# A change to a kernel

A Trainium2 kernel in Tile for eight cores. Each change is traced through the code before it is run; then its result is given, and at the end why.

## The inputs

From the reference program:

~~~python
D_MODEL = 1024
BATCH = 1
SEQ = 256
DEPTH = 2
CHUNK = 64
MIX_WIDTH = D_MODEL
N_MIXERS = 4
GROUP_WIDTH = MIX_WIDTH // N_MIXERS
POOL_WINDOWS = (2, 4, 8, 16)
POOL_GROUP = GROUP_WIDTH // len(POOL_WINDOWS)
SGU_HEADS = 4
SGU_BLOCK = 128
SGU_HEAD_DIM = GROUP_WIDTH // SGU_HEADS
LRU_BLOCKS = 4
LRU_BLOCK_DIM = GROUP_WIDTH // LRU_BLOCKS
CONV_WIDTH = 4
LRU_C = 8.0
HGRN_HEADS = 4
HGRN_HEAD_DIM = GROUP_WIDTH // HGRN_HEADS
N_IN_SLICES = 9
IN_WIDTH = N_IN_SLICES * GROUP_WIDTH
D_FF = 7 * D_MODEL // 2
N_EXPERTS = 8
TOP_K = 2
N_DENSE = (DEPTH + 1) // 2
N_MOE = DEPTH // 2
EPS = 1e-6
MIN_FORGET = 1e-30
kernel_name = 'hybrid_stream_block'
~~~

The reference program's inputs, by name, type and shape, before any split over the cores:

~~~text
x: bfloat16 [1, 256, 1024]
c: bfloat16 [1, 1024]
w_mod: bfloat16 [2, 1024, 6144]
b_mod: bfloat16 [2, 6144]
norm_mix: bfloat16 [2, 1024]
norm_ffn: bfloat16 [2, 1024]
norm_final: bfloat16 [1024]
w_in: bfloat16 [2, 1024, 2304]
w_out: bfloat16 [2, 1024, 1024]
pool_w: bfloat16 [2, 4, 64, 64]
pool_scale: bfloat16 [2, 256]
pool_out_norm: bfloat16 [2, 256]
sgu_ws: bfloat16 [2, 4, 128, 128]
sgu_b: bfloat16 [2, 4, 128]
sgu_out_norm: bfloat16 [2, 256]
conv_w: bfloat16 [2, 4, 256]
conv_b: bfloat16 [2, 256]
lru_wa: bfloat16 [2, 4, 64, 64]
lru_ba: bfloat16 [2, 256]
lru_wx: bfloat16 [2, 4, 64, 64]
lru_bx: bfloat16 [2, 256]
lru_lambda: bfloat16 [2, 256]
lru_out_norm: bfloat16 [2, 256]
hgrn_gamma: bfloat16 [2, 256]
hgrn_out_norm: bfloat16 [2, 256]
ffn_w1: bfloat16 [1, 1024, 3584]
ffn_w3: bfloat16 [1, 1024, 3584]
ffn_w2: bfloat16 [1, 3584, 1024]
router_w: bfloat16 [1, 1024, 8]
router_b: bfloat16 [1, 8]
moe_w1: bfloat16 [1, 8, 1024, 3584]
moe_w3: bfloat16 [1, 8, 1024, 3584]
moe_w2: bfloat16 [1, 8, 3584, 1024]
~~~

## The kernel

This version passes the check below. Lines that stand in the diff are not repeated here, as marked.

~~~python
import numpy as np
import ml_dtypes
import concourse.bass as bass
import concourse.tile as tile
from concourse import mybir
BF = mybir.dt.bfloat16
F32 = mybir.dt.float32
AF = mybir.ActivationFunctionType
OP = mybir.AluOpType
G8 = [list(range(8))]
H4 = ("core_a", "core_b")
A8 = ("core_a", "core_b", "hbm")
EPS = 1e-6
def input_shard_spec():
    return {
        "w_mod": (None, None, A8),
        "b_mod": (None, A8),
        "w_out": (None, None, A8),
        "pool_w": (None, H4, None, None),
        "pool_scale": (None, H4),
        "sgu_ws": (None, H4, None, None),
        "sgu_b": (None, H4, None),
        "conv_w": (None, None, H4),
        "conv_b": (None, H4),
        "lru_wa": (None, H4, None, None),
        "lru_ba": (None, H4),
        "lru_wx": (None, H4, None, None),
        "lru_bx": (None, H4),
        "lru_lambda": (None, H4),
        "hgrn_gamma": (None, H4),
        "ffn_w1": (None, None, A8),
        "ffn_w3": (None, None, A8),
        "ffn_w2": (None, A8, None),
        "moe_w1": (None, A8, None, None),
        "moe_w3": (None, A8, None, None),
        "moe_w2": (None, A8, None, None),
    }
def _tables():
    bf = ml_dtypes.bfloat16
    ident = np.eye(128, dtype=np.float32)
    pool = np.zeros((4, 128, 2, 256), np.float32)
    for g, win in enumerate((2, 4, 8, 16)):
        for t in range(256):
            n = min(t + 1, win)
            for s in range(t - n + 1, t + 1):
                pool[g, s % 128, s // 128, t] += 1.0 / n
            pool[g, t % 128, t // 128, t] -= 1.0
    s = np.arange(32)[:, None]
    t = np.arange(32)[None, :]
    m6 = np.zeros((128, 6, 32), np.float32)
    lv = [(s == t)]
    for L in (1, 2, 4, 8, 16):
        lv.append((s // (2 * L) == t // (2 * L)) & (s % (2 * L) < L) & (t % (2 * L) >= L))
    for i, m in enumerate(lv):
        m6[:, i, :] = np.tile(m.astype(np.float32), (4, 1))
    s = np.arange(128)[:, None]
    t = np.arange(128)[None, :]
    m2 = np.zeros((128, 2, 128), np.float32)
    for i, L in enumerate((32, 64)):
        m2[:, i, :] = (s // (2 * L) == t // (2 * L)) & (s % (2 * L) < L) & (t % (2 * L) >= L)
    qm = np.zeros((128, 4, 32), np.float32)
    for p in range(128):
        qm[p, p // 32, :] = 1.0
    tri = (s <= t).astype(np.float32)
    blk = (s // 64 == t // 64).astype(np.float32) / 256.0
    sel = np.zeros((128, 128), np.float32)
# ... lines 67 to 74 stand in the diff
    nc = tc.nc
    V, S, PE, GP, SP = nc.vector, nc.scalar, nc.tensor, nc.gpsimd, nc.sync
    out = outs[0]
    cnp, pnp = _tables()
# ... lines 79 to 85 stand in the diff
            return pool.tile(shape, dt, name=name, tag=name, **kw)
        S.preload_act_table_set("exp_and_others")
        sp_pid = SP.partition_id()
        sp_h = SP.snap(sp_pid // 2)
        v_pid = V.partition_id()
        v_h = V.snap(v_pid // 2)
        v_j = V.snap(v_pid % 2)
        xt = t_("xt", [128, 2, 1024], BF, cst)
        SP.dma_start(out=xt[:], in_=ins["x"][0].rearrange("(b p) d -> p b d", p=128))
        cw = cnp.shape[1]
        con = t_("con", [128, cw], BF, cst)
        S.dma_start(out=con[:], in_=ctab[:, :])
        o = 0
        ident = con[:, 0:128]; o = 128
        m6 = con[:, o:o + 192].rearrange("p (l t) -> p l t", l=6); o += 192
        m2 = con[:, o:o + 256].rearrange("p (l t) -> p l t", l=2); o += 256
        qm = con[:, o:o + 128].rearrange("p (q t) -> p q t", q=4); o += 128
# ... lines 103 to 136 stand in the diff
        def small(name, shape, src, eng, dt=BF):
            tl = t_(name, shape, dt, cst)
            eng.dma_start(out=tl[:], in_=src, allow_slow_non_contiguous=True) if False else eng.dma_start(out=tl[:], in_=src)
            return tl
        bmod = small("bmod", [128, 2, 6], ins["b_mod"][:, :].rearrange("l (m p) -> p l m", p=128), S)
        nmix = small("nmix", [128, 2, 8], ins["norm_mix"][:, :].rearrange("l (k p) -> p l k", p=128), S)
        nffn = small("nffn", [128, 2, 8], ins["norm_ffn"][:, :].rearrange("l (k p) -> p l k", p=128), S)
        nfin = small("nfin", [128, 8], ins["norm_final"][:].rearrange("(k p) -> p k", p=128), S)
        pw = small("pw", [64, 2, 64], ins["pool_w"][:, 0].rearrange("l i j -> i l j"), GP)
        psc = small("psc", [64, 2], ins["pool_scale"][:, :].rearrange("l c -> c l"), GP)
        ws = small("ws", [128, 2, 128], ins["sgu_ws"][:, 0].rearrange("l t s -> t l s"), GP)
        sgb = small("sgb", [1, 2, 128], ins["sgu_b"][:, 0:1].rearrange("l o t -> o l t"), GP)
        gain = t_("gain", [128, 2, 8], BF, cst)
        for m, nme in enumerate(("pool_out_norm", "sgu_out_norm", "lru_out_norm", "hgrn_out_norm")):
            for l in range(2):
                GP.dma_start(out=gain[(m % 2) * 64:(m % 2) * 64 + 64, l, m // 2::2],
                             in_=ins[nme][l].rearrange("(h q) -> q h", q=64))
        cvw = t_("cvw", [64, 2, 4], BF, cst)
        for l in range(2):
            GP.dma_start(out=cvw[:, l, :], in_=ins["conv_w"][l].rearrange("k c -> c k"))
        cvb = t_("cvb", [128, 2], BF, cst)
        for hf in range(2):
            GP.dma_start(out=cvb[hf * 64:hf * 64 + 64, :], in_=ins["conv_b"][:, :].rearrange("l c -> c l"))
        wax = t_("wax", [64, 2, 128], BF, cst)
        GP.dma_start(out=wax[:, :, 0:64], in_=ins["lru_wa"][:, 0].rearrange("l i j -> i l j"))
        GP.dma_start(out=wax[:, :, 64:128], in_=ins["lru_wx"][:, 0].rearrange("l i j -> i l j"))
        bax = t_("bax", [128, 2], BF, cst)
        GP.dma_start(out=bax[0:64, :], in_=ins["lru_ba"][:, :].rearrange("l c -> c l"))
        GP.dma_start(out=bax[64:128, :], in_=ins["lru_bx"][:, :].rearrange("l c -> c l"))
        lam = small("lam", [64, 2], ins["lru_lambda"][:, :].rearrange("l c -> c l"), GP)
        gam = small("gam", [64, 2], ins["hgrn_gamma"][:, :].rearrange("l c -> c l"), GP)
        rw = small("rw", [128, 8, 8], ins["router_w"][0].rearrange("(k p) e -> p k e", p=128), GP)
# ... lines 169 to 183 stand in the diff
        V.memset(onesk[:], 1.0 / 1024)
        ones64 = t_("ones64", [128, 64], BF, cst)
        V.memset(ones64[:], 1.0 / 64)
        xpad = t_("xpad", [64, 259], BF, cst)
        V.memset(xpad[:, 0:3], 0.0)
        RS1 = t_("RS1", [128, 256], BF, cst)
        V.memset(RS1[64:128, :], 1.0)
        onef = t_("onef", [128, 256], F32, cst)
        V.memset(onef[:], 1.0)
        def rsq(dst, src, tmp):
            S.activation(tmp, src, AF.Ln, bias=EPS)
            S.activation(dst, tmp, AF.Exp, scale=-0.5)
        def sil2(dst, th, x):
            V.scalar_tensor_tensor(dst, th, 1.0, x, OP.add, OP.mult)
        lamf = t_("lamf", [64, 2], F32, cst)
        V.tensor_copy(lamf[:], lam[:])
        la = t_("la", [64, 2], F32, cst)
        V.scalar_tensor_tensor(la[:], lamf[:], -1.0, lamf[:], OP.mult, OP.min)
        S.activation(la[:], la[:], AF.Exp)
        S.activation(la[:], la[:], AF.Ln, bias=1.0)
        V.tensor_scalar(lamf[:], lamf[:], 0.0, None, OP.min)
        c2 = t_("c2", [64, 2], F32, cst)
        V.tensor_sub(c2[:], lamf[:], la[:])
        V.tensor_scalar(c2[:], c2[:], 4.0, None, OP.mult)
        c16 = t_("c16", [64, 2], F32, cst)
        V.tensor_scalar(c16[:], c2[:], 2.0, None, OP.mult)
        baxh = t_("baxh", [128, 2], F32, cst)
        V.tensor_scalar(baxh[:], bax[:], 0.5, None, OP.mult)
        cvbf = t_("cvbf", [128, 2], F32, cst)
        V.tensor_copy(cvbf[:], cvb[:])
        pscf = t_("pscf", [64, 2], F32, cst)
        V.tensor_copy(pscf[:], psc[:])
        lbt = t_("lbt", [64, 1], F32, cst)
        V.tensor_sub(lbt[:], gam[:, 1:2], gam[:, 0:1])
        S.activation(lbt[:], lbt[:], AF.Tanh, scale=0.5)
        hc = t_("hc", [128, 4], F32, cst)
        V.tensor_scalar(hc[64:128, 0:1], lbt[:], -0.25, 0.25, OP.mult, OP.add)
        V.tensor_scalar(hc[64:128, 1:2], lbt[:], 0.25, 0.75, OP.mult, OP.add)
        V.tensor_scalar(hc[64:128, 2:3], lbt[:], 0.125, -0.125, OP.mult, OP.add)
        V.tensor_scalar(hc[64:128, 3:4], lbt[:], -0.125, 0.125, OP.mult, OP.add)
        cvwf = t_("cvwf", [64, 2, 4], F32, cst)
        V.tensor_copy(cvwf[:], cvw[:])
        cdg = t_("cdg", [64, 2, 4, 128], BF, cst)
        for l in range(2):
            for k in range(4):
                V.tensor_scalar(cdg[:, l, k, :], dup[0:64, :], cvwf[:, l, k:k + 1], None, OP.mult)
        wsT = t_("wsT", [128, 2, 128], BF, cst)
        for l in range(2):
            p_ = pp.tile([128, 1024], BF, name="psb", tag="ps")
            PE.transpose(p_[:, 0:128], ws[:, l, :], ident)
            V.tensor_mul(wsT[:, l, :], p_[:, 0:128], tri)
        xall = t_("xall", [128, 8, 256], BF, wk)
        for q in range(2):
            p_ = pp.tile([128, 1024], BF, name="psb", tag="ps")
            for kk in range(4):
                for b in range(2):
                    k = q * 4 + kk
                    PE.transpose(p_[:, kk * 256 + b * 128: kk * 256 + (b + 1) * 128], xt[:, b, k * 128:(k + 1) * 128], ident)
            V.tensor_copy(xall[:, q * 4:(q + 1) * 4, :], p_[:].rearrange("p (k t) -> p k t", k=4))
        xown = t_("xown", [128, 256], F32, cst)
        V.tensor_copy(xown[:], xall[:, bass.ds(v_pid, 1), :].rearrange("p o t -> p (o t)"))
        cps = pp.tile([128, 1024], BF, name="psb", tag="ps")
        PE.transpose(cps[:, 0:8], c8[:], ident[0:8, 0:8])
        cth = t_("cth", [128, 8], F32, cst)
        S.activation(cth[:], cps[:, 0:8], AF.Tanh, scale=0.5)
        cact = t_("cact", [128, 8], BF, cst)
        sil2(cact[:], cth[:], cps[:, 0:8])
        def collective(dst, src, repeat=None, rearrange=None, reduce=None):
            kw = dict(repeat=repeat) if repeat else (dict(rearrange=rearrange) if rearrange else dict(reduce=reduce, op=OP.add))
            with tc.collective(replica_groups=G8, shared_outs=[dst], shared_ins=[src] if reduce else [], sems=1) as cc:
                (r,) = cc.sems
                n = cc.remote_dma_broadcast_einops(dst, src, remote_sem=r, **kw)
                cc.wait_inc(r, n, acquire=[dst], acquire_for_writing=[src] if reduce else [])
        def do_mod(l, w):
            mp = ps()
            for m in range(6):
                for k in range(8):
                    PE.matmul(mp[:, m:m + 1], w[:, k, m * 128:(m + 1) * 128], cact[:, k:k + 1], start=(k == 0), stop=(k == 7))
            mo = t_(f"mo{l}", [128, 6], F32, cst)
            V.scalar_tensor_tensor(mo[:], mp[:, 0:6], 0.5, bmod[:, l, :], OP.mult, OP.add)
            mc = t_(f"mc{l}", [128, 8, 6], F32, cst)
            collective(mc[:], mo[:], repeat="R p m -> S p R m")
            mcf = mc[:].rearrange("p r m -> p (r m)")
            gc = t_(f"gc{l}", [128, 2, 8], F32, cst)
            V.scalar_tensor_tensor(gc[:, 0, :], mcf[:, 8:16], 1.0, nmix[:, l, :], OP.add, OP.mult)
# ... lines 269 to 283 stand in the diff
            for k in range(8):
                PE.matmul(p_[:, 0:256], onesk[:], sq[:, k, :], start=(k == 0), stop=(k == 7))
            r = t_("rstd", [128, 256], BF)
            rl = t_("rl", [128, 256])
            rsq(r[:], p_[:, 0:256], rl[:])
            return r
        def norm_h(src, gcol, shcol):
            r = rms_bcast(src, "n")
            h = t_("h", [128, 8, 256], BF)
            xr = t_("xr", [128, 8, 256], BF)
            for k in range(8):
                V.tensor_mul(xr[:, k, :], src[:, k, :], r[:])
                if k % 2 == 0:
                    S.activation(h[:, k, :], xr[:, k, :], AF.Identity, bias=shcol[:, k:k + 1], scale=gcol[:, k:k + 1])
                else:
                    V.tensor_scalar(h[:, k, :], xr[:, k, :], gcol[:, k:k + 1], shcol[:, k:k + 1], OP.mult, OP.add)
            return h
        def share_x():
            xs = t_("xs", [128, 256], BF)
            V.tensor_copy(xs[:], xown[:])
# ... lines 304 to 314 stand in the diff
                p_ = ps()
                for k in range(8):
                    PE.matmul(p_[:, 0:256], wf[:, k, i * 128:(i + 1) * 128], h[:, k, :], start=(k == 0), stop=(k == 7))
                return p_
            psC = feat(2)
            psB = feat(1)
            psT = []
            for b in range(2):
                p_ = ps()
                for k in range(8):
                    PE.matmul(p_[:, 0:384], h[:, k, b * 128:(b + 1) * 128], wtk[:, k, :], start=(k == 0), stop=(k == 7))
                psT.append(p_)
            psA = feat(0)
            y2 = t_("y2", [128, 2, 256], BF)
            tok = t_("tok", [128, 2, 128], BF)
            for b in range(2):
                S.copy(tok[:, b, :], psT[b][:, 256:384])
            S.preload_act_table_set("gelu_apprx_tanh_and_others")
            thC = t_("thC", [128, 256])
            S.activation(thC[:], psC[:, 0:256], AF.Tanh, scale=0.5)
            S.copy(xpad[:, 3:259], psB[0:64, 0:256])
            thg = t_("thg", [128, 256])
            S.activation(thg[64:128, :], psB[64:128, 0:256], AF.Tanh, scale=0.5)
            uu = t_("uu", [128, 256])
            S.activation(uu[:], psA[:, 0:256], AF.Gelu_apprx_tanh)
            vf = t_("vf", [128, 2, 256])
            for b in range(2):
                S.activation(vf[:, b, :], psT[b][:, 0:256], AF.Gelu_apprx_tanh)
            psX = ps()
            for k in range(4):
                PE.matmul(psX[:, 0:256], cdg[:, l, k, :], xpad[:, k:k + 256], start=(k == 0), stop=(k == 3))
            xc2 = t_("xc2", [128, 256])
            S.activation(xc2[64:128, :], psX[64:128, 0:256], AF.Identity, bias=cvbf[64:128, l:l + 1])
            xcb = t_("xcb", [64, 256], BF)
            V.tensor_scalar(xcb[:], psX[0:64, 0:256], cvbf[0:64, l:l + 1], None, OP.add)
            psG = ps()
            PE.matmul(psG[:, 0:256], wax[:, l, :], xcb[:], start=True, stop=True)
            thG = t_("thG", [128, 256])
            S.activation(thG[:], psG[:, 0:256], AF.Tanh, scale=0.5, bias=baxh[:, l:l + 1])
            S.preload_act_table_set("natural_log_exp_and_others")
            q2 = t_("q2", [64, 256])
            sil2(q2[:], thC[0:64, :], psC[0:64, 0:256])
            Fc = t_("Fc", [64, 256])
            kk = t_("kk", [64, 256])
            if l == 0:
                V.tensor_scalar(kk[:], thC[64:128, :], -0.25, 0.25, OP.mult, OP.add)
                V.tensor_scalar(Fc[:], thC[64:128, :], 0.5, 0.5, OP.mult, OP.add)
            else:
                V.tensor_scalar(Fc[:], thC[64:128, :], hc[64:128, 0:1], hc[64:128, 1:2], OP.mult, OP.add)
                V.tensor_scalar(kk[:], thC[64:128, :], hc[64:128, 2:3], hc[64:128, 3:4], OP.mult, OP.add)
            V.tensor_scalar(Fc[:], Fc[:], 1e-30, None, OP.max)
            Bc = t_("Bc", [64, 256])
# ... lines 367 to 374 stand in the diff
                for b in range(2):
                    for qd in range(4):
                        c0 = b * 128 + qd * 32
                        PE.matmul(pS[qd * 32:qd * 32 + 32, idx, b, :], lh[:, c0:c0 + 32], rh[:, c0:c0 + 32], start=True, stop=True)
            diag(0, kb, qb)
            ps2 = ps()
            p2 = ps2[:].rearrange("p (l b t) -> p l b t", l=2, b=2)
            ps3 = ps()
            L = 1
            idx = 1
            while L <= 128:
                QK = wk.tile([64, 256], BF, name="QK", tag="QK", bufs=3)
                def vw(tl):
                    return tl[:].rearrange("p (n s l) -> p n s l", s=2, l=L)
                nb = 128 // L
                V.tensor_mul(vw(QK)[:, :, 0, :], vw(kk)[:, :, 0, :], vw(Bc)[:, :, 0, :])
                V.tensor_mul(vw(QK)[:, :, 1, :], vw(q2)[:, :, 1, :], vw(Fc)[:, :, 1, :])
                if L < 128:
                    V.tensor_mul(vw(Bc)[:, :, 0, :], vw(Bc)[:, :, 0, :], vw(Fc)[:, :, 1, L - 1:L].to_broadcast([64, nb, L]))
                    V.tensor_mul(vw(Fc)[:, :, 1, :], vw(Fc)[:, :, 1, :], vw(Fc)[:, :, 0, L - 1:L].to_broadcast([64, nb, L]))
                if L <= 16:
                    diag(idx, QK, QK)
                elif L <= 64:
                    for b in range(2):
                        PE.matmul(p2[:, 0 if L == 32 else 1, b, :], QK[:, b * 128:(b + 1) * 128], QK[:, b * 128:(b + 1) * 128], start=True, stop=True)
                else:
                    PE.matmul(ps3[:, 0:128], QK[:, 0:128], QK[:, 128:256], start=True, stop=True)
                idx += 1
                L *= 2
            sm = t_("sm", [128, 6, 2, 32])
            V.tensor_mul(sm[:], pS, m6.unsqueeze(2).to_broadcast([128, 6, 2, 32]))
            sr = t_("sr", [128, 2, 32])
            V.tensor_reduce(sr[:], sm[:].rearrange("p l b t -> p b t l"), mybir.AxisListType.X, OP.add)
            Sd = t_("Sd", [128, 2, 4, 32], BF)
            for b in range(2):
# ... lines 410 to 415 stand in the diff
            for b in range(2):
                oo = psO[64:128, b * 128:(b + 1) * 128]
                vt = tok[:, b, 64:128]
                PE.matmul(oo, vt, s2[:, 0, b, :], start=True, stop=False)
                PE.matmul(oo, vt, s2[:, 1, b, :], start=False, stop=False)
                if b == 1:
                    PE.matmul(oo, tok[:, 0, 64:128], s3[:], start=False, stop=False)
                PE.matmul(oo, vt, Sd[:, b].rearrange("p q t -> p (q t)"), start=False, stop=True)
            sqo = t_("sqo", [128, 256], BF)
            S.activation(sqo[64:128, :], psO[64:128, 0:256], AF.Square)
            psN = ps()
            PE.matmul(psN[64:128, 0:256], ones64[64:128, :], sqo[64:128, :], start=True, stop=True)
            rso = t_("rso", [128, 256])
            rsq(rso[64:128, :], psN[64:128, 0:256], rso[64:128, :])
            sg = t_("sg", [128, 256])
# ... lines 431 to 470 stand in the diff
            collective(yg[:], ysd[:], repeat="R p t -> S p R t")
            sq = t_("sq", [128, 8, 256], BF)
            for r in range(8):
                if r % 2 == 0:
                    V.tensor_mul(sq[:, r, :], yg[:, r, :], yg[:, r, :])
                else:
                    S.activation(sq[:, r, :], yg[:, r, :], AF.Square)
            RS0 = t_("RS0", [128, 256], BF)
            for j in range(2):
                p_ = ps()
                for hh_ in range(4):
                    PE.matmul(p_[:, 0:256], blk, sq[:, 2 * hh_ + j, :], start=(hh_ == 0), stop=(hh_ == 3))
                if j == 0:
                    rl = t_("rl", [128, 256])
                    rsq(RS0[:], p_[:, 0:256], rl[:])
                else:
                    rl = t_("rl2", [64, 256])
                    rsq(RS1[0:64, :], p_[0:64, 0:256], rl[:])
            ys = t_("xr", [128, 8, 256], BF)
            psY = ps()
            for r in range(8):
                V.tensor_mul(ys[:, r, :], yg[:, r, :], (RS0 if r % 2 == 0 else RS1)[:])
                PE.matmul(psY[:, 0:256], wos[:, r, :], ys[:, r, :], start=(r == 0), stop=(r == 7))
            V.scalar_tensor_tensor(xown[:], psY[:, 0:256], go[:, 0:1], xown[:], OP.mult, OP.add)
            return share_x()
        def reduce_add(part, go):
            fo = t_("fo", [128, 256], BF)
# ... lines 498 to 509 stand in the diff
            for k in range(8):
                PE.matmul(p1[0:112, 0:256], f1[:, k, f * 112:(f + 1) * 112], h[:, k, :], start=(k == 0), stop=(k == 7))
            for k in range(8):
                PE.matmul(p3[0:112, 0:256], f3[:, k, f * 112:(f + 1) * 112], h[:, k, :], start=(k == 0), stop=(k == 7))
            s_ = wk.tile([128, 256], BF, name="sil", tag="sil", bufs=2)
            S.activation(s_[0:112, :], p1[0:112, 0:256], AF.Silu)
            V.tensor_mul(hid[:, f, :], p3[0:112, 0:256], s_[0:112, :])
        part = t_("yg", [128, 8, 256], BF)
        for d in range(8):
            p_ = ps()
            for f in range(4):
# ... lines 521 to 532 stand in the diff
            for k in range(8):
                PE.matmul(pl[:, 0:8], h[:, k, b * 128:(b + 1) * 128], rw[:, k, :], start=False, stop=(k == 7))
            lg = wk.tile([128, 8], F32, name="lg", tag="lg", bufs=2)
            V.tensor_copy(lg[:], pl[:, 0:8])
            mx = wk.tile([128, 8], F32, name="mx", tag="mx", bufs=2)
            V.max(mx[:], lg[:])
            lo = wk.tile([128, 4], F32, name="lo", tag="lo", bufs=2)
            V.tensor_copy(lo[:, 0:1], lg[:, bass.ds(v_pid, 1)])
            V.tensor_add(lo[:, 1:2], mx[:, 0:1], mx[:, 1:2])
# ... lines 542 to 581 stand in the diff
        nff = t_("nff", [128, 8], F32, cst)
        V.tensor_copy(nff[:], nfin[:])
        fin = t_("h", [128, 8, 256], BF)
        for k in range(8):
            V.scalar_tensor_tensor(fin[:, k, :], xa[:, k, :], nff[:, k:k + 1], r[:], OP.mult, OP.mult)
        ot = wk.tile([128, 2, 1024], BF, name="ot", tag="yg")
        for b in range(2):
            p_ = pp.tile([128, 1024], BF, name="psb", tag="ps")
            for k in range(8):
                PE.transpose(p_[:, k * 128:(k + 1) * 128], fin[:, k, b * 128:(b + 1) * 128], ident)
            (V.tensor_copy if b else S.copy)(ot[:, b, :], p_[:])
            SP.dma_start(out=out[0, b * 128:(b + 1) * 128, :], in_=ot[:, b, :])
~~~

## The check

Each version is built for the chip and then run in the instruction-level simulator with its race detector on. The run must end, and the outputs must be finite and agree with the reference within bounds. A version can fail by a data race, a semaphore race, a deadlock, NaN or inf, wrong values, a read of memory that it has not written, or a refusal by the build. The simulator fills memory that was never written with NaN and refuses most reads of bytes that still belong to an earlier tile. Tile gives a tile its slot at its first write; tiles of one tag take their slots in the order in which the code first writes them, while other ready work may be reordered; a deadlock over slots is found when the kernel is built. The race detector takes semaphore waits and drains, with what follows from them, as order. Queue order serves between TensorE's matmuls and transposes, except in the row-tile case below; on another engine it does not order a compute instruction's write after an earlier compute instruction's read, whatever the distance. It also counts as data races, when nothing orders them, two engines on one PSUM bank and 32-partition quadrant, reads included; two matmuls from different row tiles of one tiling mode into one bank and quadrant; and two Pool instructions in which different Q7 cores both read or both write the same 16 partitions, the cores being counted from each operand's start partition. A wait on an engine's compute instruction covers its earlier compute instructions. Most reads of SBUF or PSUM bytes last written under another tensor's name are refused, padding included.

## Change 1, to the kernel above

~~~diff
--- before.py
+++ after.py
@@ -67,8 +67,9 @@
     sel[np.arange(128), np.arange(128)] = 1.0
     dup = np.concatenate([np.eye(64), np.eye(64)], 1)
     dup = np.concatenate([dup, dup], 0)
+    iot = np.tile(np.arange(1, 257, dtype=np.float32)[None, :], (128, 1))
     consts = np.concatenate(
-        [ident, m6.reshape(128, -1), m2.reshape(128, -1), qm.reshape(128, -1), tri, blk, dup], axis=1
+        [ident, m6.reshape(128, -1), m2.reshape(128, -1), qm.reshape(128, -1), tri, blk, dup, iot], axis=1
     )
     return consts.astype(bf), pool.astype(bf)
 def kernel(tc, ins, outs):
@@ -79,7 +80,8 @@
     ctab = nc.inline_tensor(cnp, name="ctab")
     ptab = nc.inline_tensor(pnp, name="ptab")
     with tc.sbuf_pool(name="cst", bufs=1) as cst, tc.sbuf_pool(name="wk", bufs=1) as wk, \
-            tc.sbuf_pool(name="wt", bufs=1) as wp, tc.psum_pool(name="ps", bufs=8) as pp:
+            tc.sbuf_pool(name="wt", bufs=1) as wp, tc.psum_pool(name="ps", bufs=8) as pp, \
+            tc.manual_schedule(engines={mybir.EngineType.Activation}):
         def ps(p=128, n=256, dt=F32, name="ps"):
             return pp.tile([128, 512], F32, name=name, tag="ps")
         def t_(name, shape, dt=F32, pool=wk, **kw):
@@ -103,34 +105,43 @@
         tri = con[:, o:o + 128]; o += 128
         blk = con[:, o:o + 128]; o += 128
         dup = con[:, o:o + 128]; o += 128
+        iot = con[:, o:o + 256]; o += 256
         def wtile(name, shape, tag, bufs=1):
             return wp.tile(shape, BF, name=name, tag=tag, bufs=bufs)
-        wmod = []
+        gate = [None]
+        NB = 11
+        def ld(out_, in_):
+            d = SP.dma_start(out=out_, in_=in_)
+            if gate[0] is not None:
+                tc.add_manual_dep(d.ins, gate[0].ins.name,
+                                  mybir.DependencyInfo(mybir.DependencyClass.Sync, mybir.DependencyReason.DATA),
+                                  reason="pace the weight loads")
+            return d
         def load_mod(l):
             w = wtile(f"wm{l}", [128, 8, 768], "wm")
             v = ins["w_mod"][l].rearrange("(k p) n -> p k n", p=128)
             for q in range(2):
-                SP.dma_start(out=w[:, :, q * 384:(q + 1) * 384], in_=v[:, :, q * 384:(q + 1) * 384])
+                ld(w[:, :, q * 384:(q + 1) * 384], v[:, :, q * 384:(q + 1) * 384])
             return w
         c8 = t_("c8", [8, 128], BF, cst)
         S.dma_start(out=c8[:], in_=ins["c"][0].rearrange("(k p) -> k p", p=128))
         wm0 = load_mod(0)
         FS = {"pg": 4, "pu": 1, "px": 3, "dg": 8, "dq": 5, "dfz": 6}
         def load_win(l):
-            wf = wtile(f"wf{l}", [128, 8, 384], "wf", 2)
-            wtk = wtile(f"wtk{l}", [128, 8, 384], "wtk", 2)
+            wf = wtile(f"wf{l}", [128, 8, 384], "wf", 1)
+            wtk = wtile(f"wtk{l}", [128, 8, 384], "wtk", 1)
             v = ins["w_in"][l].rearrange("(k p) n -> p k n", p=128)
             for i, nme in ((4, "dq"), (5, "dfz"), (2, "px"), (3, "dg"), (0, "pg"), (1, "pu")):
-                SP.dma_start(out=wf[:, :, i * 64:(i + 1) * 64], in_=v[:, :, bass.ds(FS[nme] * 256 + sp_h * 64, 64)])
-            SP.dma_start(out=wtk[:, :, 0:256], in_=v[:, :, 512:768])
-            SP.dma_start(out=wtk[:, :, 256:320], in_=v[:, :, bass.ds(sp_h * 64, 64)])
-            SP.dma_start(out=wtk[:, :, 320:384], in_=v[:, :, bass.ds(7 * 256 + sp_h * 64, 64)])
+                ld(wf[:, :, i * 64:(i + 1) * 64], v[:, :, bass.ds(FS[nme] * 256 + sp_h * 64, 64)])
+            ld(wtk[:, :, 0:256], v[:, :, 512:768])
+            ld(wtk[:, :, 256:320], v[:, :, bass.ds(sp_h * 64, 64)])
+            ld(wtk[:, :, 320:384], v[:, :, bass.ds(7 * 256 + sp_h * 64, 64)])
             return wf, wtk
         def load_wout(l):
-            w = wtile(f"wo{l}", [128, 8, 128], "wo", 2)
+            w = wtile(f"wo{l}", [128, 8, 128], "wo", 1)
             v = ins["w_out"][l].rearrange("(m h q) n -> m q h n", m=4, q=64)
             for m in range(4):
-                SP.dma_start(out=w[(m % 2) * 64:(m % 2) * 64 + 64, m // 2::2, :], in_=v[m])
+                ld(w[(m % 2) * 64:(m % 2) * 64 + 64, m // 2::2, :], v[m])
             return w
         win0 = load_win(0)
         wo0 = load_wout(0)
@@ -169,15 +180,6 @@
         rb = small("rb", [1, 8], ins["router_b"][:, :], GP)
         pm = t_("pm", [128, 2, 256], BF, cst)
         SP.dma_start(out=pm[:], in_=ptab[bass.ds(sp_h, 1)].rearrange("o p b t -> p (o b) t"))
-        wm1 = load_mod(1)
-        f1 = wtile("f1", [128, 8, 448], "mw", 9)
-        f3 = wtile("f3", [128, 8, 448], "mw", 9)
-        f2 = wtile("f2", [112, 4, 1024], "mw", 9)
-        SP.dma_start(out=f1[:], in_=ins["ffn_w1"][0].rearrange("(k p) n -> p k n", p=128))
-        SP.dma_start(out=f3[:], in_=ins["ffn_w3"][0].rearrange("(k p) n -> p k n", p=128))
-        SP.dma_start(out=f2[:], in_=ins["ffn_w2"][0].rearrange("(f p) n -> p f n", p=112))
-        win1 = load_win(1)
-        wo1 = load_wout(1)
         ones = t_("ones", [128, 128], BF, cst)
         V.memset(ones[:], 1.0)
         onesk = t_("onesk", [128, 128], BF, cst)
@@ -269,15 +271,17 @@
             V.scalar_tensor_tensor(gc[:, 1, :], mcf[:, 32:40], 1.0, nffn[:, l, :], OP.add, OP.mult)
             go = t_(f"go{l}", [128, 2], F32, cst)
             V.tensor_copy(go[:, 0:1], mcf[:, bass.ds(v_pid + 16, 1)])
-            V.tensor_copy(go[:, 1:2], mcf[:, bass.ds(v_pid + 40, 1)])
-            return mcf, gc, go
+            gi = V.tensor_copy(go[:, 1:2], mcf[:, bass.ds(v_pid + 40, 1)])
+            return mcf, gc, go, gi
         mod = [None, None]
         mod[0] = do_mod(0, wm0)
         def rms_bcast(src, name):
             sq = t_("sq", [128, 8, 256], BF)
             for k in range(8):
                 if k % 2 == 0:
-                    V.tensor_mul(sq[:, k, :], src[:, k, :], src[:, k, :])
+                    i_ = V.tensor_mul(sq[:, k, :], src[:, k, :], src[:, k, :])
+                    if k == 0:
+                        gate[0] = i_
                 else:
                     S.activation(sq[:, k, :], src[:, k, :], AF.Square)
             p_ = ps()
@@ -304,11 +308,14 @@
             xa = t_("xall", [128, 8, 256], BF)
             collective(xa[:], xs[:], repeat="R p t -> S p R t")
             return xa
+        hook = [None]
         def mixers(l, xa, win, wo):
             wf, wtk = win
-            mcf, gc, go = mod[l]
+            mcf, gc, go, _ = mod[l]
             S.preload_act_table_set("natural_log_exp_and_others")
             h = norm_h(xa, gc[:, 0, :], mcf[:, 0:8])
+            if hook[0] is not None:
+                hook[0]()
             wos = t_("wos", [128, 8, 128], BF)
             V.tensor_mul(wos[:], wo[:], gain[:, l, :].unsqueeze(2).to_broadcast([128, 8, 128]))
             def feat(i):
@@ -367,8 +374,8 @@
             GP.memset(Bc[:], 1.0)
             qb = t_("qb", [64, 256], BF)
             kb = t_("kb", [64, 256], BF)
-            S.copy(qb[:], q2[:])
-            S.copy(kb[:], kk[:])
+            V.tensor_copy(qb[:], q2[:])
+            V.tensor_copy(kb[:], kk[:])
             psS = ps()
             pS = psS[:, 0:384].rearrange("p (l b t) -> p l b t", l=6, b=2)
             def diag(idx, lh, rh):
@@ -410,6 +417,40 @@
                 V.tensor_mul(Sd[:, b], qm, sr[:, b, :].unsqueeze(1).to_broadcast([128, 4, 32]))
             s2 = t_("s2", [128, 2, 2, 128], BF)
             V.tensor_mul(s2[:], p2, m2.unsqueeze(2).to_broadcast([128, 2, 2, 128]))
+            aa = t_("aa", [64, 256])
+            S.activation(aa[:], thG[0:64, :], AF.Exp, scale=c2[:, l:l + 1], bias=c2[:, l:l + 1])
+            st = t_("st", [64, 256])
+            S.activation(st[:], thG[0:64, :], AF.Exp, scale=c16[:, l:l + 1], bias=c16[:, l:l + 1])
+            V.tensor_scalar(st[:], st[:], 1.0, 1.0, OP.min, OP.subtract)
+            S.activation(st[:], st[:], AF.Ln, scale=-0.25, bias=1e-37)
+            S.activation(st[:], st[:], AF.Exp, scale=0.5)
+            gx = t_("gx", [64, 256])
+            sil2(gx[:], thG[64:128, :], xc2[64:128, :])
+            V.tensor_mul(gx[:], gx[:], st[:])
+            hh = t_("hh", [64, 256])
+            V.tensor_tensor_scan(hh[:], aa[:], gx[:], 0.0, OP.mult, OP.add)
+            V.tensor_mul(y2[0:64, 1, :], uu[0:64, :], hh[:])
+            vn = t_("vn", [128, 2, 64], BF)
+            psZ = ps()
+            for b in range(2):
+                bs = wk.tile([128, 6], F32, name="bs", tag="bs", bufs=2)
+                V.bn_stats(bs[:], vf[:, b, :])
+                mv = wk.tile([128, 2], F32, name="mv", tag="mv", bufs=2)
+                V.bn_aggr(mv[:], bs[:])
+                rsq(mv[:, 1:2], mv[:, 1:2], mv[:, 1:2])
+                V.tensor_scalar(vn[:, b, :], vf[:, b, bass.ds(v_h * 64, 64)], mv[:, 0:1], mv[:, 1:2], OP.subtract, OP.mult)
+                zz = psZ[64:128, b * 128:(b + 1) * 128]
+                PE.matmul(zz, ones[0:1, 0:64], sgb[:, l, :], start=True, stop=False)
+                PE.matmul(zz, vn[:, b, :], wsT[:, l, :], start=False, stop=True)
+            V.tensor_mul(y2[64:128, 0, :], uu[64:128, :], psZ[64:128, 0:256])
+            psD = ps()
+            for b in range(2):
+                PE.matmul(psD[0:64, 0:256], tok[:, b, 0:64], pm[:, b, :], start=(b == 0), stop=(b == 1))
+            dT = t_("dT", [64, 256], BF)
+            S.copy(dT[:], psD[0:64, 0:256])
+            psP = ps()
+            PE.matmul(psP[0:64, 0:256], pw[:, l, :], dT[:], start=True, stop=True)
+            S.activation(y2[0:64, 0, :], psP[0:64, 0:256], AF.Identity, scale=pscf[:, l:l + 1])
             s3 = t_("s3", [128, 128], BF)
             S.copy(s3[:], ps3[:, 0:128])
             psO = ps()
@@ -431,40 +472,6 @@
             sil2(sg[64:128, :], thg[64:128, :], psB[64:128, 0:256])
             V.tensor_mul(sg[64:128, :], sg[64:128, :], rso[64:128, :])
             V.scalar_tensor_tensor(y2[64:128, 1, :], psO[64:128, 0:256], 0.5, sg[64:128, :], OP.mult, OP.mult)
-            aa = t_("aa", [64, 256])
-            S.activation(aa[:], thG[0:64, :], AF.Exp, scale=c2[:, l:l + 1], bias=c2[:, l:l + 1])
-            st = t_("st", [64, 256])
-            S.activation(st[:], thG[0:64, :], AF.Exp, scale=c16[:, l:l + 1], bias=c16[:, l:l + 1])
-            V.tensor_scalar(st[:], st[:], 1.0, 1.0, OP.min, OP.subtract)
-            S.activation(st[:], st[:], AF.Ln, scale=-0.25, bias=1e-37)
-            S.activation(st[:], st[:], AF.Exp, scale=0.5)
-            gx = t_("gx", [64, 256])
-            sil2(gx[:], thG[64:128, :], xc2[64:128, :])
-            V.tensor_mul(gx[:], gx[:], st[:])
-            hh = t_("hh", [64, 256])
-            V.tensor_tensor_scan(hh[:], aa[:], gx[:], 0.0, OP.mult, OP.add)
-            V.tensor_mul(y2[0:64, 1, :], uu[0:64, :], hh[:])
-            vn = t_("vn", [128, 2, 64], BF)
-            psZ = ps()
-            for b in range(2):
-                bs = wk.tile([128, 6], F32, name="bs", tag="bs", bufs=2)
-                V.bn_stats(bs[:], vf[:, b, :])
-                mv = wk.tile([128, 2], F32, name="mv", tag="mv", bufs=2)
-                V.bn_aggr(mv[:], bs[:])
-                rsq(mv[:, 1:2], mv[:, 1:2], mv[:, 1:2])
-                V.tensor_scalar(vn[:, b, :], vf[:, b, bass.ds(v_h * 64, 64)], mv[:, 0:1], mv[:, 1:2], OP.subtract, OP.mult)
-                zz = psZ[64:128, b * 128:(b + 1) * 128]
-                PE.matmul(zz, ones[0:1, 0:64], sgb[:, l, :], start=True, stop=False)
-                PE.matmul(zz, vn[:, b, :], wsT[:, l, :], start=False, stop=True)
-            V.tensor_mul(y2[64:128, 0, :], uu[64:128, :], psZ[64:128, 0:256])
-            psD = ps()
-            for b in range(2):
-                PE.matmul(psD[0:64, 0:256], tok[:, b, 0:64], pm[:, b, :], start=(b == 0), stop=(b == 1))
-            dT = t_("dT", [64, 256], BF)
-            S.copy(dT[:], psD[0:64, 0:256])
-            psP = ps()
-            PE.matmul(psP[0:64, 0:256], pw[:, l, :], dT[:], start=True, stop=True)
-            S.activation(y2[0:64, 0, :], psP[0:64, 0:256], AF.Identity, scale=pscf[:, l:l + 1])
             ysd = t_("ysd", [128, 256], BF)
             V.tensor_copy(ysd[:], y2[:, bass.ds(v_j, 1), :].rearrange("p o t -> p (o t)"))
             yg = t_("yg", [128, 8, 256], BF)
@@ -498,12 +505,35 @@
             collective(fo[:], part[:], reduce="R p S t -> S p t")
             V.scalar_tensor_tensor(xown[:], fo[:], go[:, 1:2], xown[:], OP.mult, OP.add)
             return share_x()
+        gate[0] = mod[0][3]
+        f1 = wtile("f1", [128, 8, 448], "mw", NB)
+        f3 = wtile("f3", [128, 8, 448], "mw", NB)
+        f2 = wtile("f2", [112, 4, 1024], "mw", NB)
+        ld(f1[:], ins["ffn_w1"][0].rearrange("(k p) n -> p k n", p=128))
+        ld(f3[:], ins["ffn_w3"][0].rearrange("(k p) n -> p k n", p=128))
+        ld(f2[:], ins["ffn_w2"][0].rearrange("(f p) n -> p f n", p=112))
+        wm1 = load_mod(1)
         xa = mixers(0, xall, win0, wo0)
-        mod[1] = do_mod(1, wm1)
-        mcf, gc, go = mod[0]
+        mcf, gc, go, _ = mod[0]
         S.preload_act_table_set("natural_log_exp_and_others")
         h = norm_h(xa, gc[:, 1, :], mcf[:, 24:32])
         S.preload_act_table_set("silu_and_others")
+        win1 = load_win(1)
+        wo1 = load_wout(1)
+        moe = []
+        def load_moe():
+            i = len(moe)
+            if i < 14:
+                w = wp.tile([128, 8, 512], BF, name=f"mw{i}", tag="mw", bufs=NB)
+                q = i // 2
+                ld(w[:], ins["moe_w1" if i % 2 == 0 else "moe_w3"][0, 0].rearrange("(k p) n -> p k n", p=128)[:, :, q * 512:(q + 1) * 512])
+            else:
+                w = wp.tile([128, 14, 256], BF, name=f"mw{i}", tag="mw", bufs=NB)
+                q, fh = (i - 14) // 2, (i - 14) % 2
+                ld(w[:], ins["moe_w2"][0, 0].rearrange("(f p) n -> p f n", p=128)[:, fh * 14:(fh + 1) * 14, q * 256:(q + 1) * 256])
+            moe.append(w)
+        load_moe()
+        mod[1] = do_mod(1, wm1)
         hid = t_("hid0", [112, 4, 256], BF)
         for f in range(4):
             p1, p3 = ps(), ps()
@@ -521,12 +551,14 @@
                 PE.matmul(p_[:, 0:256], f2[:, f, d * 128:(d + 1) * 128], hid[:, f, :], start=(f == 0), stop=(f == 3))
             (V.tensor_copy if d % 2 else S.copy)(part[:, d, :], p_[:, 0:256])
         xa = reduce_add(part, go)
+        hook[0] = lambda: [load_moe() for _ in range(6)]
         xa = mixers(1, xa, win1, wo1)
-        mcf, gc, go = mod[1]
+        mcf, gc, go, _ = mod[1]
         S.preload_act_table_set("natural_log_exp_and_others")
         h = norm_h(xa, gc[:, 1, :], mcf[:, 24:32])
         S.preload_act_table_set("silu_and_others")
-        cmb = t_("cmb", [128, 2], BF)
+        cmb = t_("cmb", [128, 2], F32)
+        mk = t_("mk", [128, 2], BF)
         for b in range(2):
             pl = ps()
             PE.matmul(pl[:, 0:8], ones[0:1, :], rb[:], start=True, stop=False)
@@ -542,40 +574,90 @@
             V.scalar_tensor_tensor(lo[:, 2:3], lo[:, 0:1], 2.0, lo[:, 1:2], OP.mult, OP.subtract)
             S.activation(lo[:, 2:3], lo[:, 2:3], AF.Tanh, scale=0.5)
             V.tensor_scalar(lo[:, 2:3], lo[:, 2:3], 0.5, 0.5, OP.mult, OP.add)
-            V.scalar_tensor_tensor(cmb[:, b:b + 1], lo[:, 0:1], mx[:, 1:2], lo[:, 2:3], OP.is_ge, OP.mult)
-        cb = t_("cb", [128, 256], BF)
-        pcb = ps()
+            V.tensor_copy(cmb[:, b:b + 1], lo[:, 2:3])
+            V.tensor_tensor(mk[:, b:b + 1], lo[:, 0:1], mx[:, 1:2], OP.is_ge)
+        for _ in range(22 - len(moe)):
+            load_moe()
+        I32 = mybir.dt.int32
+        pr = ps()
+        PE.matmul(pr[:, 0:1], tri, mk[:, 0:1], start=True, stop=True)
+        PE.matmul(pr[:, 1:2], tri, mk[:, 1:2], start=True, stop=False)
+        PE.matmul(pr[:, 1:2], ones[:], mk[:, 0:1], start=False, stop=True)
+        PE.matmul(pr[0:1, 2:3], ones[:, 0:1], mk[:, 0:1], start=True, stop=False)
+        PE.matmul(pr[0:1, 2:3], ones[:, 0:1], mk[:, 1:2], start=False, stop=True)
+        cnt = t_("cnt", [1, 1], I32, cst)
+        V.tensor_scalar(cnt[:], pr[0:1, 2:3], 1.0, None, OP.max)
+        n_pe = PE.value_load(cnt[0:1, 0:1], min_val=1, max_val=256)
+        n_s = S.value_load(cnt[0:1, 0:1], min_val=1, max_val=256)
+        n_v = V.value_load(cnt[0:1, 0:1], min_val=1, max_val=256)
+        rpe, rs_, rv = PE.shape_register(0), S.shape_register(0), V.shape_register(0)
+        PE.move_shape([rpe], [[(1, n_pe)]])
+        S.move_shape([rs_], [[(1, n_s)]])
+        V.move_shape([rv], [[(1, n_v)]])
+        rk = t_("rk", [128, 2], F32, cst)
+        V.tensor_mul(rk[:], pr[:, 0:2], mk[:])
+        Pm = t_("Pm", [128, 2, 256], BF)
+        Pw = t_("Pw", [128, 2, 256], BF)
         for b in range(2):
-            PE.matmul(pcb[:, b * 128:(b + 1) * 128], cmb[:, b:b + 1].to_broadcast([128, 128]), ident, start=True, stop=True)
-        V.tensor_copy(cb[:], pcb[:, 0:256])
+            V.tensor_scalar(Pm[:, b, :], iot, rk[:, b:b + 1], None, OP.is_equal)
+            V.tensor_scalar(Pw[:, b, :], Pm[:, b, :], cmb[:, b:b + 1], None, OP.mult)
+        htok = t_("htok", [128, 2, 1024], BF)
+        for b in range(2):
+            p_ = pp.tile([128, 1024], BF, name="psb", tag="ps")
+            for k in range(8):
+                PE.transpose(p_[:, k * 128:(k + 1) * 128], h[:, k, b * 128:(b + 1) * 128], ident)
+            (V.tensor_copy if b else S.copy)(htok[:, b, :], p_[:])
+        hg = t_("hg", [128, 8, 256], BF)
+        for kp in range(4):
+            p_ = ps()
+            for kk_ in range(2):
+                k = kp * 2 + kk_
+                for b in range(2):
+                    PE.matmul(p_[:, kk_ * 256:kk_ * 256 + 256], htok[:, b, k * 128:(k + 1) * 128], Pm[:, b, :], start=(b == 0), stop=(b == 1))
+            (V.tensor_copy if kp % 2 else S.copy)(hg[:, 2 * kp:2 * kp + 2, :], p_[:].rearrange("p (k t) -> p k t", k=2))
+        Cm = t_("Cm", [128, 2, 256], BF)
+        p_ = pp.tile([128, 1024], BF, name="psb", tag="ps")
+        for hf in range(2):
+            for b in range(2):
+                PE.transpose(p_[:, hf * 256 + b * 128:hf * 256 + (b + 1) * 128], Pw[:, b, hf * 128:(hf + 1) * 128], ident)
+        V.tensor_copy(Cm[:], p_[:, 0:512].rearrange("p (h t) -> p h t", h=2))
+        yf = t_("yf", [128, 8, 256], BF)
+        GP.memset(yf[:], 0.0)
         hid = t_("hid1", [128, 28, 256], BF)
-        NB = 9
         for q in range(7):
-            w1 = wp.tile([128, 8, 512], BF, name="mw", tag="mw", bufs=NB)
-            w3 = wp.tile([128, 8, 512], BF, name="mw", tag="mw", bufs=NB)
-            SP.dma_start(out=w1[:], in_=ins["moe_w1"][0, 0].rearrange("(k p) n -> p k n", p=128)[:, :, q * 512:(q + 1) * 512])
-            SP.dma_start(out=w3[:], in_=ins["moe_w3"][0, 0].rearrange("(k p) n -> p k n", p=128)[:, :, q * 512:(q + 1) * 512])
+            w1, w3 = moe[2 * q], moe[2 * q + 1]
             for ff in range(4):
                 p1, p3 = ps(), ps()
                 for k in range(8):
-                    PE.matmul(p1[:, 0:256], w1[:, k, ff * 128:(ff + 1) * 128], h[:, k, :], start=(k == 0), stop=(k == 7))
+                    PE.matmul(p1[:, 0:256].shape_from_register(rpe), w1[:, k, ff * 128:(ff + 1) * 128], hg[:, k, :].shape_from_register(rpe), start=(k == 0), stop=(k == 7))
                 for k in range(8):
-                    PE.matmul(p3[:, 0:256], w3[:, k, ff * 128:(ff + 1) * 128], h[:, k, :], start=(k == 0), stop=(k == 7))
+                    PE.matmul(p3[:, 0:256].shape_from_register(rpe), w3[:, k, ff * 128:(ff + 1) * 128], hg[:, k, :].shape_from_register(rpe), start=(k == 0), stop=(k == 7))
                 s_ = wk.tile([128, 256], BF, name="sil", tag="sil", bufs=2)
                 S.activation(s_[:], p1[:, 0:256], AF.Silu)
-                V.tensor_mul(s_[:], s_[:], cb[:])
                 V.tensor_mul(hid[:, q * 4 + ff, :], p3[:, 0:256], s_[:])
-        part = t_("yg", [128, 8, 256], BF)
-        w2 = []
-        for q in range(7):
-            w = wp.tile([128, 4, 1024], BF, name="mw", tag="mw", bufs=NB)
-            SP.dma_start(out=w[:], in_=ins["moe_w2"][0, 0].rearrange("(f p) n -> p f n", p=128)[:, q * 4:(q + 1) * 4, :])
-            w2.append(w)
         for d in range(8):
             p_ = ps()
             for f in range(28):
-                PE.matmul(p_[:, 0:256], w2[f // 4][:, f % 4, d * 128:(d + 1) * 128], hid[:, f, :], start=(f == 0), stop=(f == 27))
-            (V.tensor_copy if d % 2 else S.copy)(part[:, d, :], p_[:, 0:256])
+                w = moe[14 + (d // 2) * 2 + f // 14]
+                PE.matmul(p_[:, 0:256].shape_from_register(rpe), w[:, f % 14, (d % 2) * 128:(d % 2) * 128 + 128], hid[:, f, :].shape_from_register(rpe), start=(f == 0), stop=(f == 27))
+            if d % 2:
+                V.tensor_copy(yf[:, d, :].shape_from_register(rv), p_[:, 0:256].shape_from_register(rv))
+            else:
+                S.activation(yf[:, d, :].shape_from_register(rs_), p_[:, 0:256].shape_from_register(rs_), AF.Copy)
+        yt = t_("htok", [128, 2, 1024], BF)
+        for hf in range(2):
+            p_ = pp.tile([128, 1024], BF, name="psb", tag="ps")
+            for d in range(8):
+                PE.transpose(p_[:, d * 128:(d + 1) * 128], yf[:, d, hf * 128:(hf + 1) * 128], ident)
+            (V.tensor_copy if hf else S.copy)(yt[:, hf, :], p_[:])
+        part = t_("yg", [128, 8, 256], BF)
+        for dp in range(4):
+            p_ = ps()
+            for dd in range(2):
+                d = dp * 2 + dd
+                for hf in range(2):
+                    PE.matmul(p_[:, dd * 256:dd * 256 + 256], yt[:, hf, d * 128:(d + 1) * 128], Cm[:, hf, :], start=(hf == 0), stop=(hf == 1))
+            (V.tensor_copy if dp % 2 else S.copy)(part[:, 2 * dp:2 * dp + 2, :], p_[:].rearrange("p (k t) -> p k t", k=2))
         xa = reduce_add(part, go)
         S.preload_act_table_set("natural_log_exp_and_others")
         r = rms_bcast(xa, "f")
~~~

### Trace

1. The diff, hunk by hunk.
   - `_tables`: `iot`, 256 columns, appended to `con`.
   - Pools: `tc.manual_schedule` over Activation.
   - Loads: `ld` with a manual dependency on `gate[0]`; `wf`, `wtk`, `wo` go from 2 buffers to 1; tag `mw` goes from 9 to `NB = 11`.
   - Early `f1`/`f3`/`f2`, `wm1`, `win1`, `wo1` loads move later.
   - `do_mod` also returns its last copy; `rms_bcast` sets `gate[0]`; `mixers` gets a hook.
   - `qb`, `kb` move to VectorE; the LRU, SGU and pool block moves ahead of `s3`/`psO`.
   - Main body: `load_moe` makes 22 `mw` tiles.
   - Router: `cmb` becomes F32, `mk` is new, ranks go into `pr`, the count into `cnt`, then three shape registers.
   - Expert: new `Pm`, `Pw`, `htok`, `hg`, `Cm`, `yf`; matmuls with register shapes; a scatter back into `part`.

2. Table: is `iot` exact in bf16? Its values run 1 to 256, all integers with at most 8 significant bits, so yes. The `consts` order ends `dup, iot`, and the slicing reads `dup` then `iot`. Column total: 128+192+256+128+128+128+128+256 = 1344, or 2688 bytes. This closes.

3. Slots of `mw`: can the 22 loads block for ever? First writes: `f1`, `f3`, `f2` take slots 0 to 2; moe0 slot 3; the hook's six are moe1 to moe6 in slots 4 to 9; moe7 takes slot 10. moe8 to moe10 wait for the dense FFN's readers, long past. moe11 waits for moe0, read in q = 0; moe14 waits for moe3, read in q = 1; moe21 waits for moe10, read in q = 5. Every release needs only earlier tiles, and w2 is read after q = 6. The final output DMAs on SP follow. No cycle is seen.

4. Single-buffer weights: `win1` is called after `mixers(0)`, so its writes wait for that layer's matmuls, which do not need it. `wm1` waits for `do_mod(0)`'s matmuls. `gate[0]` always names an instruction traced earlier: first `mod[0][3]`, then the k = 0 multiply of the latest `rms_bcast`. This closes.

5. Moved mixer block: `aa` reads `thG`; `gx` reads `xc2`; `psZ` reads `vn`; `dT` reads `psD`. All of these are written above the new place. PSUM tiles live across it: `psB` is read later by `sil2(sg...)`, and `ps3` by `s3`; `psS` and `ps2` were evacuated above, and `psC`, `psX`, `psG` had their last readers by this block. Live through it are `psB`, `ps3`, then `psZ`, `psD`, `psP`, within eight. ACT's written order matches: `s3` only follows work whose inputs come first.

6. Rank: `pr[:, 0:1]` is `tri.T @ mk`, an inclusive prefix sum; column 1 adds the total of block 0. Each column group is started and stopped before the next opens, so the bit clearing of a later start does not cut off a pending accumulation. `rk = pr * mk` makes unchosen tokens 0, which no `iot` value equals. `cnt` is at least 1. The algebra closes.

7. Register shapes: who writes the columns past n? Take n = 64. `PE.matmul(p1[:, 0:256].shape_from_register(rpe), ...)` writes columns 0 to 63 of a fresh `ps` slot. `S.activation(s_[:], p1[:, 0:256], AF.Silu)` then reads 256 columns, and `V.tensor_mul(hid[:, q * 4 + ff, :], p3[:, 0:256], s_[:])` does the same with `p3`. No line fills columns 64 to 255 of these tiles; the slot's bytes come from an earlier PSUM tile such as `hg`'s `p_`. On values this would be harmless, as the second stage reads only n columns of `hid`. Under the check, such a read of another tile's bytes is refused. This follows to a failure on any run with n below 256. `yf` by contrast has `GP.memset(yf[:], 0.0)`.

8. Space: does the kernel still fit? Bytes per partition. Pool `wt`: `wm` 12288, `wf` 6144, `wtk` 6144, `wo` 2048, `mw` 11 × 8192 = 90112; total 116736. Earlier it was 12288+12288+12288+4096+73728 = 114688.

9. Pool `wk`, distinct tags with one buffer unless stated.
   - `xall`, `sq`, `h`, `xr`, `yg`: 20480.
   - `hid1` 14336, `hid0` 2048, `wos` 2048, `vf` 2048.
   - 1024 each: `rl`, `y2`, `thC`, `thg`, `uu`, `xc2`, `thG`, `q2`, `Fc`, `kk`, `Bc`, `s2`, `aa`, `st`, `gx`, `hh`, `rso`, `sg`, `rl2`, and `sil` twice 512: 20480.
   - `QK` 1536, `sm` 1536.
   - 512 each: `rstd`, `xs`, `tok`, `xcb`, `qb`, `kb`, `Sd`, `dT`, `sqo`, `ysd`, `RS0`, `fo`: 6144.
   - `sr`, `vn`, `s3`: 768.
   - New: `htok`, `hg`, `yf` at 4096, `Pm`, `Pw`, `Cm` at 1024: 15360.
   
   Sum 86784, plus a few hundred for the router's small tiles.

10. Pool `cst`: `xt` 4096, `con` 2688, `xown` 1024, `onef` 1024, `cdg` 2048, `pm` 1024, `wsT`, `ws`, `sgb`, `RS1`, `wax` 2560, `xpad` 518, `ones`, `onesk`, `pw`, `c8` 1024, and about 1000 in small tiles: roughly 17000. Grand total 116736 + 86784 + 17000 = about 220500 bytes, or 215 KiB. The Trainium skill's SBUF page gives 224 KiB active, about 208 KiB (212992 bytes) usable after the descriptor scratch. The excess is about 7.5 KB. The passing version, by the same sum, is near 203000 bytes, which fits. The pools are all open for the whole body, so nothing is shared between tags.

11. Other operands: `yf` memset on GpSimd is in SBUF, which is legal. The bf16 transposes into PSUM write even unit-step runs. `cnt` is an SBUF int32 written by VectorE. None stands out.

12. Weighing: two faults remain. The allocation exceeds usable SBUF by about 7 KiB and would stop the build; the read past n in `p1`/`p3` would be refused in the simulator if the build went through. The build comes first, so a refusal for lack of space is forecast, with the stale PSUM read as the next candidate.

Verdict before the run: the build refuses it (chance of passing: 10 in 100).

### Result

The version was refused by the build.

~~~text
ValueError: Not enough space for pool "wt" with 114 kb per partition, max_allocated=0 in MemoryType.SB. There was 105.34375 kb per partition left
Pool allocated at kernel.py:91
~~~

## Trying a fix

Steps 8 to 10 found the refusal: step 8's 116736 bytes are the message's 114 kb for pool "wt", against 105.34375 kb left, 8864 bytes short. One `mw` buffer is 8192 bytes, so two must go. Step 7's stale `p1`/`p3` reads are mended too.

~~~diff
--- before.py
+++ after.py
@@ -110,5 +110,5 @@
             return wp.tile(shape, BF, name=name, tag=tag, bufs=bufs)
         gate = [None]
-        NB = 11
+        NB = 9
         def ld(out_, in_):
             d = SP.dma_start(out=out_, in_=in_)
@@ -624,4 +624,6 @@
         yf = t_("yf", [128, 8, 256], BF)
         GP.memset(yf[:], 0.0)
+        gz = t_("gz", [128, 2, 256], BF)
+        GP.memset(gz[:], 0.0)
         hid = t_("hid1", [128, 28, 256], BF)
         for q in range(7):
@@ -633,7 +635,7 @@
                 for k in range(8):
                     PE.matmul(p3[:, 0:256].shape_from_register(rpe), w3[:, k, ff * 128:(ff + 1) * 128], hg[:, k, :].shape_from_register(rpe), start=(k == 0), stop=(k == 7))
-                s_ = wk.tile([128, 256], BF, name="sil", tag="sil", bufs=2)
-                S.activation(s_[:], p1[:, 0:256], AF.Silu)
-                V.tensor_mul(hid[:, q * 4 + ff, :], p3[:, 0:256], s_[:])
+                S.activation(gz[:, 0, :].shape_from_register(rs_), p1[:, 0:256].shape_from_register(rs_), AF.Silu)
+                V.tensor_copy(gz[:, 1, :].shape_from_register(rv), p3[:, 0:256].shape_from_register(rv))
+                V.tensor_mul(hid[:, q * 4 + ff, :], gz[:, 1, :], gz[:, 0, :])
         for d in range(8):
             p_ = ps()
~~~

With `NB = 9` pool "wt" takes 98 KiB; `gz` adds 1 KiB per partition, leaving about 6.3. moe9 then waits for moe0 and moe21 for moe12, all read before their successors are needed. Reads of `p1` and `p3` stop at column n, and `gz` is zero beyond it. The copy of `p3` rounds once more to bf16, a small risk; faults in the count registers or ranks may still be hidden. Chance of passing: 62 in 100.

The patched version passed the check.

The run confirms the space repair, though the patched version was not run on a chip; that `p1`/`p3` needed mending was never run alone. "two must go" is too strong: sharing existing `wk` slots would also free the bytes. For the check the patch cures the fault. It gives up the `NB` rise from 9 to 11, adds a VectorE copy per `ff`, and drops the two-buffer `sil` overlap here for the single `gz`.

## Why change 1 failed

The message gives the rule: pool `wt` must fit in what the pools opened before it leave. Before the change it needed 114688 bytes, so `NB = 11` was nearly paid for by the single-buffered `wf`, `wtk` and `wo`. Pool `wt` itself grew by only 2048 bytes. What grew most is `wk`, where `t_` makes each new name a new tag. The kernel before fitted because its expert block opened fewer new slots there.

On a chip. The build refuses this version, so no program exists and nothing reaches a chip.

The trace in hindsight. The forecast was right, and steps 8 to 10 decided it. Step 10's "excess is about 7.5 KB" is short of the 8864 bytes in the message. The likely gap is the small tiles, which steps 9 and 10 estimated. Step 12's "about 7 KiB" repeats it; the value is 8.66 KiB. Step 5 is loose where it says that all it lists is written above the new place: `vn` and `psD` are written inside the moved block, ahead of their readers, so no harm follows.

The second fault that step 7 forecasts was never reached, because the build refused first. The patched version removes those reads, so no run shows whether the simulator would have refused them.

To carry over. When a change adds tiles or buffers to any of the SBUF pools that are open together, sum every pool in bytes by tag, and check whether each new name opens a new tag or reuses one whose tile is no longer needed.
